# A change to a kernel

A Trainium2 kernel in raw Bass. Each change is traced through the code before it is run; then its result is given, and at the end why.

## The inputs

From the reference program:

~~~python
D_MODEL = 1024
BATCH = 1
SEQ = 256
DEPTH = 4
CHUNK = 64
N_MIXERS = 3
HEAD_DIM = 64
N_HEADS = D_MODEL // HEAD_DIM
D_FF = -(-8 * D_MODEL // (3 * 256)) * 256
RMS_EPS = 1e-6
ROPE_THETA = 10000.0
RW_DECAY_LORA = max(32, int(round(1.8 * D_MODEL ** 0.5 / 32)) * 32)
RW_AAA_LORA = max(32, int(round(1.8 * D_MODEL ** 0.5 / 32)) * 32)
RW_MV_LORA = max(32, int(round(1.3 * D_MODEL ** 0.5 / 32)) * 32)
RW_GATE_LORA = max(32, int(round(0.6 * D_MODEL ** 0.8 / 32)) * 32)
RW_GN_EPS = HEAD_DIM * 1e-5
SB_QBLOCK = 128
DS_TOPK_MAX = 256
DS_IDX_HEADS = 8
DS_IDX_DIM = 64
DS_QBLOCK = CHUNK
DS_IN_WIDTH = 3 * D_MODEL + DS_IDX_HEADS * DS_IDX_DIM + DS_IDX_DIM + DS_IDX_HEADS
N_RWKV = (DEPTH + 2) // 3
N_SB = (DEPTH + 1) // 3
N_DSA = DEPTH // 3
DEPTH_2 = 2
N_HEADS_A = 8
N_HEADS_B = 8
D_A = N_HEADS_A * HEAD_DIM
D_B = N_HEADS_B * HEAD_DIM
D_MIX = D_A + D_B
D_IN = 4 * D_A + 4 * D_B
DILATED_PATTERNS = ((128, 1), (512, 4), (2048, 16))
MOBA_BLOCK = 256
def setup_inputs(seed=0):
    out = dict(first_inputs(seed))
    for name, value in second_inputs(seed + 1).items():
        if name != "x":
            out[name + "_2"] = value
    return out
def setup_inputs(seed=0):
    import zlib
    import numpy as np
    out = dict(_drawn_inputs(seed))
    spreads = {}
    factors = {'norm_mix': 2.905,
     'norm_ffn': 3.805,
     'rw_w1': 8.0,
     'rw_w2': 8.0,
     'rw_a0': 3.064,
     'rw_v0': 8.0,
     'rw_v1': 3.494,
     'rw_v2': 3.455,
     'rw_k_k': 5.496,
     'rw_k_a': 3.096,
     'rw_ln_w': 7.155,
     'rw_ln_b': 6.515,
     'ds_q_norm': 8.0,
     'ds_k_norm': 8.0,
     'pre_norm_gain_2': 3.163,
     'post_norm_gain_2': 19.067,
     'b_ada_2': 3.278}
    for name, (base, spread) in spreads.items():
        noise = np.random.default_rng([zlib.crc32(name.encode()), seed]).standard_normal(out[name].shape)
        drawn = base * np.exp(spread * noise) if base else spread * noise
        out[name] = jnp.asarray(drawn.astype(out[name].dtype))
    for name, factor in factors.items():
        out[name] = (out[name] * factor).astype(out[name].dtype)
    return out
~~~

## The kernel

This version passes the check below. Parts that the changes do not touch are left out, as marked.

~~~python
from contextlib import ExitStack
import numpy as np
import concourse.bass as bass
from concourse import mybir
ALU = mybir.AluOpType
ACT = mybir.ActivationFunctionType
F32 = mybir.dt.float32
F32R = mybir.dt.float32r
I32 = mybir.dt.int32
AX_X = mybir.AxisListType.X
P = 128
D = 1024
S = 256
# ... lines 14 to 25 left out
def const_table():
# ... lines 27 to 33 left out
    add("ones1024", np.full((P, P), 1.0 / D))
# ... lines 35 to 42 left out
    add("eye", sc == tc)
    for m in (1, *LEVELS):
        add(f"low{m}", (sc // (2 * m) == tc // (2 * m)) & (sc % (2 * m) >= m) & (tc % (2 * m) < m))
# ... lines 46 to 64 left out
    kept = sum(a.shape[1] for _, a in parts)
# ... lines 66 to 81 left out
    off, at = {}, 0
# ... lines 83 to 85 left out
    return np.ascontiguousarray(np.concatenate([a for _, a in parts], 1)), off, kept
# ... lines 87 to 91 left out
    def up(self, name, *keys):
        self.n[name] += 1
        for k in keys:
            self.value[name, k] = self.n[name]
        return self.sems[name], 1
# ... lines 97 to 100 left out
    def at(self, name, key):
        return self.sems[name], 1 if self.rehearsal else self.value[name, key]
# ... lines 103 to 105 left out
def build(nc, A, out_ap, OFF, NCONST):
    ctx = ExitStack()
    with ctx:
# ... lines 109 to 118 left out
        BUF = {}
        with ExitStack() as over:
            H_, X_ = (over.enter_context(nc.sbuf_tensor(n_, [P, 2, 2048], F32R)) for n_ in ("HH", "XH"))
            E_ = over.enter_context(nc.sbuf_tensor("XE", [P, 2, 14 * 256], F32R))
        HH, HL, XH, XL, XHe, XLe = (t[:, i, :] for t in (H_, X_, E_) for i in range(2))
# ... lines 124 to 138 left out
        book = Book({n: sem(f"s_{n}") for n in ("unit", "mm", "hi", "act", "lo", "dve", "pool")})
        up, at, mark = book.up, book.at, book.mark
# ... lines 141 to 156 left out
        def low8(m):
            return C(f"low{m}").bitcast(I32).unsqueeze(1).to_broadcast([P, 8, HD])
        def q8(ap):
            return ap.rearrange("p (q t) -> p q t", q=8)
        def GR(i):
            return BUF[i][:, :].rearrange("p (j r q t) -> p j r q t", j=2, r=2, q=8)
        def GQ(i):
            return BUF[i][:, :].rearrange("p (j q h t) -> p j q h t", j=2, q=8, h=2)
# ... lines 165 to 248 left out
        cur, bank_of, bank_free = {}, {}, {}
        def PS(*key):
            return PSB[bank_of[key]]
        def bank(e, key, *free):
            i = cur["first"] + cur["bank"] % (8 - cur["first"])
            cur["bank"] += 1
            for ev in bank_free.get(i, ()):
                e.wait_ge(*at(*ev))
            bank_free[i], bank_of[key] = free, i
            return PSB[i]
        def kept_bank(e, i, key, *free):
            for ev in bank_free.get(i, ()):
                e.wait_ge(*at(*ev))
            bank_free[i], bank_of[key] = free, i
            return PSB[i]
        def kept_pair(e, r, key, *free):
# ... lines 265 to 268 left out
            bank_of[key] = 2 * r
            return PS2[r]
        def bank_pair(e, key, *free):
            if cur["bank"] % 2:
                cur["bank"] += 1
            for i in (cur["bank"] % 8, cur["bank"] % 8 + 1):
# ... lines 275 to 277 left out
            bank_of[key] = cur["bank"] % 8
            cur["bank"] += 2
            return PS2[bank_of[key] // 2]
        def twin(key):
            o = PS2[bank_of[key] // 2]
            return o[:, :, 0:S], o[:, :, S:2 * S]
        def barrier(e, me, name, others=("mm", "unit", "act", "dve", "pool")):
            mark(me, name)
            if me == "mm":
                mark("unit", name)
            for o in others:
                if o != me and not (me == "mm" and o == "unit"):
                    e.wait_ge(*at(o, name))
        def next_units(kt):
            k = 0
            while k < kt:
                u = cur["unit"]
                cur["unit"] += 1
# ... lines 296 to 300 left out
        def fm_unit(e, key, o, kt, k0, kn, u, src, ready):
# ... lines 302 to 314 left out
            i.then_inc(*up("unit", *([key] if k0 + kn == kt else [])))
# ... lines 316 to 319 left out
        def wide_block(e, key, kt, src, ready, *free):
            o = bank_pair(e, key, *free)
            for k0, kn, u in next_units(kt):
# ... lines 323 to 333 left out
                i.then_inc(*up("unit", *([key] if k0 + kn == kt else [])))
        def tm_block(e, key, src, ready, *free):
            o = bank(e, key, *free)
            for k0, kn, u in next_units(KD):
# ... lines 338 to 350 left out
                i.then_inc(*up("unit", *([key] if k0 + kn == KD else [])))
        def raw_piece(e):
            j = raw_pieces[cur["raw"]]
            cur["raw"] += 1
            e.wait_ge(s_raw[j % RAW], landed[j])
            return j, raw[:, j % RAW, :]
        def hi(e, count=2):
            for u in range(cur["hi"], min(cur["hi"] + count, len(units))):
                j, k0, kn = units[u]
                e.wait_ge(s_raw[j % RAW], landed[j])
                if u >= UNITS:
                    e.wait_ge(book.sems["unit"], u - UNITS + 1)
                e.activation(wh[:, u % UNITS, 0:kn * 256], raw[:, j % RAW, k0 * 256:(k0 + kn) * 256], ACT.Copy).then_inc(*up("hi"))
                cur["hi"] = u + 1
        def lo(e, count=2):
            for u in range(cur["lo"], min(cur["lo"] + count, len(units))):
# ... lines 367 to 369 left out
                if u >= UNITS:
                    e.wait_ge(book.sems["unit"], u - UNITS + 1)
                e.tensor_tensor(wl[:, u % UNITS, 0:kn * 256], raw[:, j % RAW, k0 * 256:(k0 + kn) * 256],
                                wh[:, u % UNITS, 0:kn * 256].bitcast(F32), ALU.subtract).then_inc(*up("lo"))
                cur["lo"] = u + 1
# ... lines 375 to 438 left out
        def sync_program(e):
# ... lines 440 to 450 left out
            def ada_after(i):
                if i < 3:
                    return ("mm", ("sb", 0)), ("unit", ("sb", 0))
# ... lines 454 to 457 left out
                if 10 <= i < 12:
                    return (("unit", ("sb", "v", 3)),)
                return (("mm", ("ffn", 1)),)
            for j in range(len(plan)):
# ... lines 462 to 469 left out
                if j == first_piece["ffn", 0] + RAW + 3:
                    for engine in ("mm", "unit", "act", "dve", "pool"):
                        e.wait_ge(*at(engine, ("ffn", 0)))
                    e.dma_start(pos_i, A["positions_2"].to_broadcast([P, S])).then_inc(s_pos, 16)
                if j == first_piece["ffn", 2] + RAW + 3:
                    for engine in ("mm", "unit", "act", "dve", "pool"):
# ... lines 476 to 481 left out
                if j in tables:
                    stage, dst, name, width = tables[j]
                    for engine in ("mm", "unit", "act", "dve", "pool"):
# ... lines 485 to 495 left out
                if j == first_piece["ds out"] + RAW + 1:
                    for i in range(16, 20):
                        if i == 16:
                            e.wait_ge(*at("dve", ("ds", "norm k", 3)))
                        elif i == 18:
                            e.wait_ge(*at("unit", ("ds", "v", 3)))
# ... lines 502 to 505 left out
                if j == hy0 + 5:
                    for engine in ("mm", "unit", "act", "dve", "pool"):
# ... lines 508 to 576 left out
        def pe_ffn(e, layer):
            h = both(H_)
            mark("mm", ("ffn", layer))
            mark("unit", ("ffn", layer))
# ... lines 581 to 606 left out
            q.then_inc(*up("mm", ("ada block", 2 * t), ("ada block", 2 * t + 1), ("ada", t)))
        def pe_mod(e, t):
            o = bank(e, ("mod", t), ("dve", ("mod", t)))
            e.wait_ge(*at("act", ("ada", t)))
            e.matmul(o[:, 0:4], ada_rows(t), C("sel"), start=True, stop=True,
                     skip_group_check=True).then_inc(*up("mm", ("mod", t)))
        def pe_to_tm(e, key, src, j):
            for g in range(2):
                o = bank(e, (*key, g), ("act", (*key, g)))
                for u in range(4):
                    i = e.transpose(o[:, u * 128:u * 128 + 128], src[:, 4 * g + u, j * 128:j * 128 + 128], ident)
                i.then_inc(*up("mm", (*key, g)))
        def pe_rwkv(e, layer, n):
            h, sq = FM(0), FM(6)
            if n:
                pe_rms(e, ("rms w", n), None, ("f", layer - 1))
            def full(m, p, g):
                src = parts_of(*((HH, HL), (XH, XL))[p])
                fm_block(e, ("full", n, m, g), KD, src, [[("dve", ("xml", n, m, k // 2))] for k in range(KD)] if g == 0 else None,
                         ("dve", ("vmix", n, g)) if n and m == 2 else ("act", ("full", n, m, g)))
            def block_halves(m, p, g):
                key, free = ("full", n, m, g), ("dve", ("vmix", n, g)) if n and m == 2 else ("act", ("full", n, m, g))
                ready = [[("dve", ("xml", n, m, k // 2))] for k in range(KD)] if g == 0 else None
                o = kept_bank(e, 0, key, free)
                for k0, kn, u in next_units(KD):
                    fm_unit(e, key, o, KD, k0, kn, u, parts_of(*((HH, HL), (XH, XL))[p]), ready)
                    yield
            pe_lora(e, ("wa", n), down, down_mixed, 0, 128, h, ("dve", ("lora", n, 3)), ("dve", ("lora", n, 4)))
            pe_lora(e, ("g", n), down, down_mixed, 128, 256, h, ("dve", ("lora", n, 5)))
            e.wait_ge(s_lora_up, 32 * (n + 1))
            e.wait_ge(*at("act", ("wa", n)))
            for g in range(4):
                o = bank(e, ("w2", n, g), ("act", ("w2", n, g)))
                q = bank(e, ("a2", n, g), ("act", ("a2", n, g)))
                for m in range(2):
                    c = slice(g * 256 + m * P, g * 256 + m * P + P)
                    i = e.matmul(o[:, m * S:(m + 1) * S], lora_up[0:64, c], lor[0:64, :], start=True, stop=True, skip_group_check=True)
                    if m:
                        i.then_inc(*up("mm", ("w2", n, g)))
                    i = e.matmul(q[:, m * S:(m + 1) * S], lora_up[64:128, c], lor[64:128, :], start=True, stop=True, skip_group_check=True)
                i.then_inc(*up("mm", ("a2", n, g)))
            def key_norm(g):
                o = bank(e, ("kn", n, g), ("act", ("kn", n, g)))
                e.wait_ge(*at("act", ("kksq", n, g)))
                e.matmul(o[:, :], C("bones"), sq[:, 2 * g:2 * g + 2, :], start=True, stop=True, skip_group_check=True).then_inc(*up("mm", ("kn", n, g)))
            for g in range(4):
                full(1, 0, g)
            if n == 0:
                pe_late_rows(e)
            full(0, 1, 0)
            full(0, 1, 1)
            for g in range(4):
                key_norm(g)
            tw = 32 + 32 * n
            o = bank(e, ("gt", n), ("act", ("gt", n)))
            e.wait_ge(*at("dve", ("lora tail", n)))
            for k in range(KD):
                e.wait_ge(*at("dve", ("h", n, k)))
# ... lines 665 to 670 stand in the diff
            e.matmul(o[0:tw, 1:S], ident[0:2 * tw, tw:2 * tw], lor[0:2 * tw, 0:S - 1], start=False, stop=True,
# ... lines 672 to 678 stand in the diff
                by = "act" if kind == "bp" else "dve"
                os = [bank(e, (kind, n, j, par), (by, (kind, n, j, par))) for par in range(2)]
                for p_ in range(8):
                    if p_ % 4 == 0:
                        e.wait_ge(*at("dve", ({"kp": "K", "br": "R", "kr": "R"}.get(kind, "PB"), n, p_ // 4)))
                    for b in range(2):
                        tk = slice(j * P + 64 * b, j * P + 64 * b + 64)
                        for par in range(2):
                            i = e.matmul(os[par][half(b), p_ * HD:p_ * HD + HD], L[half(par), p_, tk], Rr[half(par), p_, tk],
                                         start=True, stop=True, skip_group_check=True)
                            if p_ == 7 and b == 1:
                                i.then_inc(*up("mm", (kind, n, j, par)))
            def product(o, j, par, L, Rr, accumulate=False):
                for p_ in range(8):
                    for a in range(2):
                        i = e.matmul(o[half(a), p_ * HD:p_ * HD + HD], L[half(a), j, par, p_, :], Rr(a, p_),
                                     start=not accumulate or p_ == 0, stop=not accumulate, skip_group_check=True)
                return i
            def tile_of(b, j, par):
                return lambda a, p_: b[half(a), j, par, p_, :]
            groups = [(j, par) for j in range(2) for par in range(2)]
            def quarters(key, m, j, L, Rr, by):
                os = [bank(e, (key, n, m, j, a), (by, (key, n, m, j, a))) for a in range(2)]
                for q in range(8):
                    for b in range(2):
                        for a in range(2):
                            i = e.matmul(os[a][half(b), q * HD:q * HD + HD], L[half(a), j, q, b, :], Rr[half(a), j, q, b, :],
                                         start=True, stop=True, skip_group_check=True)
                            if q == 7 and b == 1:
                                i.then_inc(*up("mm", (key, n, m, j, a)))
            def turned(m, j):
                for r in range(2):
                    o = bank(e, ("turn", n, m, j, r), ("act", ("turn", n, m, j, r)))
                    for q in range(4):
                        i = e.transpose(o[:, q * P:q * P + P], BUF[6][:, (8 * j + 4 * r + q) * P:(8 * j + 4 * r + q) * P + P], ident)
                    i.then_inc(*up("mm", ("turn", n, m, j, r)))
            def first_products(m):
                for j in range(2):
                    for a in range(2):
                        e.wait_ge(*at("act", ("bp", n, j, a)))
                        e.wait_ge(*at("dve", ("low", n, m // 2, j, a)))
                    quarters("xs", m, j, At, T, "dve" if m == 32 else "act")
                for j in range(2):
                    turned(m // 2, j)
            def second_products(m):
                for j in range(2):
                    for a in range(2):
                        e.wait_ge(*at("dve" if m == 32 else "act", ("xs", n, m, j, a)))
                        e.wait_ge(*at("act", ("turn", n, m // 2, j, a)))
                    if m == 32:
                        quarters("tt", m, j, Xw, Tw, "act")
                    else:
                        quarters("low", m, j, Tw, X1, "dve")
            def value_rates():
                e.wait_ge(*at("act", ("gv", n)))
                e.wait_ge(s_v2, 16)
                for g in range(4):
                    o = bank(e, ("v2", n, g), ("act", ("v2", n, g)))
                    for m in range(2):
                        c = slice(g * 256 + m * P, g * 256 + m * P + P)
# ... lines 739 to 752 stand in the diff
                next(values)
                second_products(LEVELS[g])
                if n and g == 0:
                    value_rates()
                next(values)
            first_products(32)
            for j in range(2):
                gram("kp", j, Kp, Pm)
            for j in range(2):
                pe_to_tm(e, ("pTM", n, j), Pm, j)
            second_products(32)
            cur["first"], cur["bank"] = 0, bank_of["tt", n, 32, 1, 1] + 1
            e.wait_ge(*at("dve" if n else "act", ("vmix", n, 3) if n else ("full", n, 2, 3)))
            for j in range(2):
                pe_to_tm(e, ("V", n, j), v_, j)
            for j in range(2):
                gram("br", j, Bt_, R_)
            for j in range(2):
                pe_to_tm(e, ("bTM", n, j), Bt_, j)
            for j, par in groups:
                e.wait_ge(*at("act", ("V", n, j, 1)))
                e.wait_ge(*at("dve", ("kp", n, j, par)))
                o = bank(e, ("G", n, j, par), ("act", ("G", n, j, par)))
                hd = lambda p_: (2 * p_ + par) * HD
                product(o, j, par, Lk, lambda a, p_: V[half(a), j, hd(p_):hd(p_) + HD]).then_inc(*up("mm", ("G", n, j, par)))
            for j in range(2):
                pe_to_tm(e, ("kTM", n, j), Kp, j)
            for j in range(2):
                gram("kr", j, Kp, R_)
            for g in range(4):
                o = bank(e, ("term", n, g), ("act", ("term", n, g)))
                e.wait_ge(*at("dve", ("term", n, g // 2)))
                e.matmul(o[:, :], C("bones"), term[:, 2 * g:2 * g + 2, :], start=True, stop=True, skip_group_check=True).then_inc(*up("mm", ("term", n, g)))
            for j in range(2):
                os = [bank(e, ("tp", n, j, a), ("act", ("tp", n, j, a))) for a in range(2)]
                e.wait_ge(*at("act", ("pTM", n, j, 1)))
                for par in range(2):
                    e.wait_ge(*at("act", ("tt", n, 32, j, par)))
                for p_ in range(8):
                    for par in range(2):
                        hd = (2 * p_ + par) * HD
                        for a in range(2):
                            i = e.matmul(os[a][half(par), p_ * HD:p_ * HD + HD], pTM[half(a), j, hd:hd + HD], Tt[half(a), j, par, p_, :],
                                         start=True, stop=True, skip_group_check=True)
                            if p_ == 7 and par == 1:
                                i.then_inc(*up("mm", ("tp", n, j, a)))
            jg, g2 = raw_piece(e)
            def gate(g):
                o = bank(e, ("gate", n, g), ("dve", ("term gated", n, g)), ("act", ("gate", n, g)))
                for m in range(2):
                    c = (2 * g + m) * P
                    e.matmul(o[:, m * S:(m + 1) * S], g2[:, c:c + P], sg[:, 0, :], start=True, stop=False, skip_group_check=True)
                    i = e.matmul(o[:, m * S:(m + 1) * S], g2[:, D + c:D + c + P], sg[:, 1, :], start=False, stop=True, skip_group_check=True)
                i.then_inc(*up("mm", ("gate", n, g), *([("raw", jg)] if g == 3 else [])))
            def u_bank(c, par):
                return PS("u", n, c // 2, par)
            def own_values(j):
                for par in range(2):
                    o = bank(e, ("u", n, j, par), ("act" if par == 0 else "dve", ("un", n, 2 * j + 1, par)))
                    e.wait_ge(*at("act", ("G", n, j, par)))
                    product(o, j, par, Tt, tile_of(Lk, j, par), True).then_inc(*up("mm", ("u", n, 2 * j, par)))
# ... lines 814 to 862 left out
            def u_tile(j, a, par, p_):
                return Un[half(a), j, par, p_, :]
# ... lines 865 to 875 left out
            def centred(t):
                for m in range(2):
                    if t == 0 and m == 1:
                        cur["bank"] += 2
# ... lines 880 to 913 left out
            cur["bank"] += 1
# ... lines 915 to 919 left out
        def pe_stickbreak(e, layer):
            mark("mm", ("sb", 0))
            mark("unit", ("sb", 0))
            mark("mm", ("tables", "sb"))
            mark("unit", ("tables", "sb"))
            cur["first"] = 4
            q_, k_, V = FM(1), FM(4), TM(5)
            h = parts_of(HH, HL)
# ... lines 928 to 1015 left out
            cur["first"] = 0
            pe_out_proj(e, layer, parts_of(XH, XL), [[("dve", ("ol", layer, k // 2))] for k in range(KD)])
            pe_mod(e, 5)
        def pe_softmax_attn(e, L, q_, k_, V):
# ... lines 1020 to 1053 left out
            cur["bank"] += 3
# ... lines 1055 to 1059 left out
        def pe_dsa(e, layer):
            mark("mm", ("ds", 0))
            mark("unit", ("ds", 0))
# ... lines 1063 to 1066 left out
            mark("unit", ("tables", "ds"))
            h = parts_of(HH, HL)
# ... lines 1069 to 1071 left out
            i = bank_of["ds", "rt"] = bank_of["rms d", 0]
# ... lines 1073 to 1129 left out
            cur["bank"] += 1
        def pe_hybrid(e, layer):
# ... lines 1132 to 1143 left out
            mark("unit", ("tables", L))
            h = parts_of(HH, HL)
            def block(name, g, engine="dve"):
                first = (name, g) == ("q", 0)
                (tm_block if name == "v" else fm_block_8)(e, (L, name, g), h, [[("dve", (L, "hl", k))] for k in range(KD)] if first else None,
# ... lines 1149 to 1257 left out
        def act_rstd(e, key):
            e.wait_ge(*at("mm", key))
            e.activation(rstd[:, :], PSB[bank_of[key]][:, 0:S], ACT.Ln, bias=bias_eps).then_inc(*up("act", (key, "ln")))
# ... lines 1261 to 1269 left out
        def act_add_x(e, tag, layer, gain):
            log_and_exp(e)
            key = "o" if tag == "o" else "d"
            for g in range(4):
                count = 6 if tag == "f" else 2
                hi(e, count if g < 3 else count - 2)
                if tag == "f" and g < 3:
                    e.wait_ge(*at("unit", ("d", layer, g)))
                    e.wait_ge(*(at("dve", ("d", layer, g - 2)) if g > 1 else at("dve", ("ac", layer, 9 + g))))
                    e.activation(two(BUF[6][:, (g % 2) * 512:(g % 2) * 512 + 512]), twin(("d", layer, g))[1], ACT.Copy).then_inc(*up("act", ("d rest", layer, g)))
                if gain is not None:
                    name, a = gain
                    e.wait_ge(*at("dve", (key, layer, g)))
                    for k in (2 * g, 2 * g + 1):
                        e.activation(FR(HH)[:, k, :], X[:, k, :], ACT.Copy, scale=col(name, k, a)).then_inc(*up("act", ("xh", tag, layer, k)))
# ... lines 1285 to 1310 left out
        def act_ffn(e, layer):
# ... lines 1312 to 1314 left out
            def rest(key, i, dst):
                e.wait_ge(*at("unit", (key, layer, i)))
                e.activation(two(dst), twin((key, layer, i))[1], ACT.Copy).then_inc(*up("act", (key + " rest", layer, i)))
            def rounded(i):
                act_split(e, act_[i % 2], hs(2 * i, 2)[0], ("ac", layer, i), ("hh", layer, i))
            for i in range(11):
# ... lines 1321 to 1323 left out
                else:
                    rounded(i - 1)
# ... lines 1326 to 1338 left out
            rounded(10)
# ... lines 1340 to 1342 left out
        def act_rwkv(e, layer, n):
# ... lines 1344 to 1347 left out
            def rounded(m, hi_, g, *free):
                for ev in free:
                    e.wait_ge(*at(*ev))
                e.wait_ge(*at("dve", ("xm", n, m, g)))
                e.activation(pair(hi_, g), mix_slot(g), ACT.Copy).then_inc(*up("act", ("xmh", n, m, g)))
            def prepare(m, hi_):
                for g in range(4):
                    rounded(m, hi_, g)
            def evac(m, g, dst):
                e.wait_ge(*at("unit", ("full", n, m, g)))
                i = e.activation(dst[:, 2 * g:2 * g + 2, :], two(PS("full", n, m, g)[:, :]), ACT.Copy)
                if m == 1:
                    e.wait_ge(*at("mm", ("g", n)))
                    for u in range(2):
                        i = e.activation(kk[:, 2 * g + u, :], PS("full", n, m, g)[:, u * S:u * S + S], ACT.Copy, scale=col("rw_k_k", 2 * g + u, n))
                i.then_inc(*up("act", ("full", n, m, g)))
# ... lines 1364 to 1373 left out
            if n:
                prepare(1, HH)
# ... lines 1376 to 1380 left out
            if n == 0:
                prepare(1, HH)
            hi(e)
            e.wait_ge(*at("mm", ("g", n)))
            e.activation(sg[:, 0, :], PS("g", n)[:, 0:S], ACT.Sigmoid).then_inc(*up("act", ("g", n)))
            for g in range(4):
                sigmoids("w2", g, "rw_w0", cum, n)
                sigmoids("a2", g, "rw_a0", a_, n)
            def key_squares(g):
                e.wait_ge(*at("act", ("full", n, 1, g)))
                e.activation(sq[:, 2 * g:2 * g + 2, :], kk[:, 2 * g:2 * g + 2, :], ACT.Square).then_inc(*up("act", ("kksq", n, g)))
            def key_norm(g):
                x = sq[:, 2 * g:2 * g + 2, :]
                e.wait_ge(*at("mm", ("kn", n, g)))
                e.activation(x, two(PS("kn", n, g)[:, :]), ACT.Relu, scale=2.0 ** 20, bias=bias_max).then_inc(*up("act", ("kn", n, g)))
                e.wait_ge(*at("act", ("kn", n, g)))
                e.activation(x, x, ACT.Ln, bias=bias_least).then_inc(*up("act", ("rn1", n, g)))
            def key_norm_exp(hf):
                x = sq[:, 4 * hf:4 * hf + 4, :]
                e.wait_ge(*at("act", ("rn1", n, 2 * hf + 1)))
                e.activation(x, x, ACT.Exp, scale=-0.5, bias=bias10).then_inc(*up("act", ("rn", n, hf)))
            hi(e)
            evac(1, 0, k_)
            prepare(0, XH)
            hi(e)
            log_and_exp(e)
            W, Wi = FM(10), cum
            e.wait_ge(*at("dve", ("cum", n)))
            e.activation(W, cum, ACT.Exp, scale=-edec).then_inc(*up("act", ("W", n)))
            hi(e)
            e.wait_ge(*at("act", ("W", n)))
            e.activation(Wi, cum, ACT.Exp, scale=edec).then_inc(*up("act", ("Wi", n)))
            key_squares(0)
            hi(e)
            for g in range(1, 4):
                evac(1, g, k_)
                key_squares(g)
            e.preload_act_table_set("natural_log")
            hi(e)
            evac(0, 0, R_)
            for g in range(4):
                key_norm(g)
            log_and_exp(e)
            key_norm_exp(0)
            key_norm_exp(1)
            def clear(j):
                e.wait_ge(*at("dve", ("rn read", n, j)))
                e.activation(BUF[6][:, j * 1024:j * 1024 + 1024].rearrange("p (q t) -> p q t", t=HD),
                             C("eye").unsqueeze(1).to_broadcast([P, 16, HD]), ACT.Copy, scale=-1.0).then_inc(*up("act", ("minus eye", n, j)))
            tw = 32 + 32 * n
            e.wait_ge(*at("mm", ("gt", n)))
            e.wait_ge(*at("mm", ("a2", n, 3)))
            e.activation(lor[0:2 * tw, :], PS("gt", n)[0:2 * tw, 0:S], ACT.Copy).then_inc(*up("act", ("gt", n)))
            hi(e)
            evac(0, 1, R_)
            clear(0)
            clear(1)
            hi(e)
            evac(0, 2, R_)
            e.wait_ge(*at("mm", ("gv", n)))
# ... lines 1441 to 1452 stand in the diff
                e.wait_ge(*at("mm", key))
                e.activation(dst, PS(*key)[:, :], ACT.Copy, scale=scale).then_inc(*up("act", key))
            def to_tm(key, dst):
                for g in range(2):
                    copy_out((*key, g), dst[:, g * 512:g * 512 + 512])
            def quarters_out(key, m, j, dst, scale=1.0):
                for a in range(2):
                    e.wait_ge(*at("mm", (key, n, m, j, 1)))
                    e.activation(dst[:, j, :, a, :], q8(PS(key, n, m, j, a)[:, :]), ACT.Copy, scale=scale).then_inc(*up("act", (key, n, m, j, a)))
            def turned(m):
                for j in range(2):
                    for r in range(2):
# ... lines 1465 to 1470 stand in the diff
                if g == 0:
                    evac(0, 3, R_)
                elif n == 0:
                    evac(2, g - 1, v_)
                for j in range(2):
                    quarters_out("xs", LEVELS[g], j, X1)
                turned(LEVELS[g] // 2)
                if g == 2:
                    e.wait_ge(*at("mm", ("gv", n)))
                    e.wait_ge(*at("dve", ("PB", n, 1)))
                    e.activation(BUF[0][:, :].rearrange("p (q t) -> p q t", t=HD), C("eye").unsqueeze(1).to_broadcast([P, 32, HD]),
                                 ACT.Copy).then_inc(*up("act", ("eye", n)))
                hi(e, 1)
                if n and g == 0:
                    for q in range(4):
                        sigmoids("v2", q, "rw_v0", vmix, 0)
            hi(e, 1)
            if n == 0:
                evac(2, 3, v_)
            turned(16)
            log_and_exp(e)
            for j in range(2):
                to_tm(("pTM", n, j), pTM[:, j, :])
            for j in range(2):
                quarters_out("tt", 32, j, Tn, -1.0)
            for j in range(2):
                to_tm(("V", n, j), V[:, j, :])
            for j in range(2):
                to_tm(("bTM", n, j), bTM[:, j, :])
            for j, par in groups:
                copy_out(("G", n, j, par), Lk[:, j, par, :])
            for j in range(2):
                to_tm(("kTM", n, j), kTM[:, j, :])
            for g in range(4):
                e.wait_ge(*at("mm", ("term", n, g)))
                e.activation(term[:, 2 * g:2 * g + 2, :], two(PS("term", n, g)[:, :]), ACT.Copy).then_inc(*up("act", ("term", n, g)))
            for j in range(2):
                for a in range(2):
                    e.wait_ge(*at("mm", ("kTM", n, 1, 1)))
                    copy_out(("tp", n, j, a), TP[:, 2 * j + a, :])
            def negate_u(c):
                j, a = c // 2, c % 2
                if c == 0:
                    e.wait_ge(*at("mm", ("tt", n, 32, 1, 1)))
                e.wait_ge(*at("mm", ("u", n, c, 0)))
                e.activation(Un[half(a), j, 0, :], PS("u", n, j, 0)[half(a), :], ACT.Copy, scale=-1.0).then_inc(*up("act", ("un", n, c, 0)))
            def y_out(c):
                e.wait_ge(*at("mm", ("y", n, c)))
                e.activation(Y[:, :, c * HD:c * HD + HD], q8(PS("y", n, c)[:, :]), ACT.Copy).then_inc(*up("act", ("y", n, c)))
            def gate(g):
                e.wait_ge(*at("mm", ("gate", n, g)))
                for m in range(2):
                    i = e.activation(FM(7)[:, 2 * g + m, :], PS("gate", n, g)[:, m * S:m * S + S], ACT.Copy, scale=col("rw_ln_w", 2 * g + m, n))
                i.then_inc(*up("act", ("gate", n, g)))
            def squares(t):
                for m in range(2):
                    if t:
# ... lines 1528 to 1565 left out
        def act_stickbreak(e, layer):
# ... lines 1567 to 1584 left out
            def rounded(g):
                e.wait_ge(*at("dve", ("sb", "o", 2 * g + 1)))
                e.activation(pair(XH, g), O[:, 2 * g:2 * g + 2, :], ACT.Copy).then_inc(*up("act", ("oh", layer, g)))
# ... lines 1588 to 1606 left out
            rounded(0)
            rounded(1)
            act_ada(e, 3)
            weights(3)
            rounded(2)
            act_ada(e, 4)
            rounded(3)
# ... lines 1614 to 1640 left out
        def act_dsa(e, layer):
# ... lines 1642 to 1655 left out
            def values(i):
                hi(e)
                e.wait_ge(*at("unit", ("ds", "v", i)))
# ... lines 1659 to 1696 left out
        def act_hybrid(e, layer):
# ... lines 1698 to 1701 left out
            for k in range(KD):
                e.wait_ge(*at("dve", (L, "h", k)))
                e.activation(FR(HH)[:, k, :], hf[:, k, :], ACT.Identity, bias=mod[:, layer, k:k + 1]).then_inc(*up("act", (L, "hh", k)))
# ... lines 1705 to 1707 left out
            def value_block(g):
                e.wait_ge(*at("unit", (L, "v", g)))
                e.activation(V[:, :, g * 256:g * 256 + 256], PS(L, "v", g)[:, :].rearrange("p (j c) -> p j c", j=2), ACT.Copy).then_inc(*up("act", (L, "v", g)))
            def block(name, g, dst, f=ACT.Copy):
                e.wait_ge(*at("unit", (L, name, g)))
# ... lines 1713 to 1898 left out
        def dve_add_x(e, tag, layer, gain):
            key = "o" if tag == "o" else "d"
            for g in range(4):
# ... lines 1902 to 1909 left out
                else:
                    e.wait_ge(*at("unit", (key, layer, g)))
                    e.tensor_tensor(xs, xs, two(PS(key, layer, g)[:, :]), ALU.add).then_inc(*up("dve", (key, layer, g)))
                if gain is not None:
                    name, a = gain
                    for k in (2 * g, 2 * g + 1):
                        e.wait_ge(*at("act", ("xh", tag, layer, k)))
                        i = e.scalar_tensor_tensor(out=FR(HL)[:, k, :], in0=X[:, k, :], scalar=col(name, k, a), in1=FR(HH)[:, k, :].bitcast(F32),
# ... lines 1918 to 1964 left out
        def dve_rwkv(e, layer, n):
# ... lines 1966 to 1981 left out
            def prepare(m, hl, *free):
                def rest(g):
                    dve_lo_part(e, mix_slot(g), (pair(hl[0], g), pair(hl[1], g)), ("act", ("xmh", n, m, g)), ("xml", n, m, g))
                for ev in free:
                    e.wait_ge(*at(*ev))
                for g in range(4):
                    e.wait_ge(*at("dve", ("step", n, g)))
                    e.wait_ge(*at("act", ("d0", n, g)))
                    if g >= 2:
                        e.wait_ge(*at("dve", ("xml", n, m, g - 2)))
# ... lines 1992 to 1999 left out
            def new_key(g):
                c = slice(2 * g, 2 * g + 2)
                e.wait_ge(*at("act", ("a2", n, g)))
                e.wait_ge(*at("dve", ("k2", n, g - 2) if g >= 2 else ("xml", n, 0, 2 + g)))
# ... lines 2004 to 2008 left out
                e.wait_ge(*at("act", ("full", n, 1, g)))
# ... lines 2010 to 2020 left out
                e.wait_ge(*now("dve"))
                e.tensor_tensor(p4[:, c, :, 1:HD], k4[:, c, :, 1:HD], w4[:, c, :, 0:HD - 1], ALU.mult).then_inc(*up("dve", ("decayed", n, hf)))
            def erase_and_write(hf):
                c = slice(4 * hf, 4 * hf + 4)
                e.wait_ge(*at("act", ("rn", n, hf)))
                e.wait_ge(*at("dve", ("decayed", n, hf)))
                e.tensor_tensor(kk[:, c, :], kk[:, c, :], rn[:, c, :], ALU.mult)
                e.tensor_tensor(a_[:, c, :], a_[:, c, :], rn[:, c, :], ALU.mult).then_inc(*up("dve", ("rn read", n, hf), ("PB", n, hf)))
            def key_decay(hf):
                c = slice(4 * hf, 4 * hf + 4)
                e.wait_ge(*at("dve", ("k2", n, 2 * hf + 1)))
                e.tensor_tensor(Wi[:, c, :], k_[:, c, :], Wi[:, c, :], ALU.mult).then_inc(*up("dve", ("K", n, hf)))
            def read_decay(hf):
                c = slice(4 * hf, 4 * hf + 4)
                e.wait_ge(*at("act", ("full", n, 0, 2 * hf + 1)))
                e.tensor_copy(wc[:, c, :], w4[:, c, :, HD - 1]).then_inc(*up("dve"))
                e.wait_ge(*now("dve"))
                e.tensor_tensor(W[:, c, :], R_[:, c, :], W[:, c, :], ALU.mult).then_inc(*up("dve", ("R", n, hf)))
            def own_term(hf):
                e.wait_ge(*at("dve", ("R", n, hf)))
                for k in range(4 * hf, 4 * hf + 4):
                    i = e.scalar_tensor_tensor(out=term[:, k, :], in0=R_[:, k, :], scalar=col("rw_r_k", k, n), in1=k_[:, k, :], op0=ALU.mult, op1=ALU.mult)
                i.then_inc(*up("dve", ("term", n, hf)))
            def value_mix(g):
                c = slice(2 * g, 2 * g + 2)
                v = two(PS("full", n, 2, g)[:, :])
                e.wait_ge(*at("unit", ("full", n, 2, g)))
                e.wait_ge(*at("act", ("v2", n, g)))
                e.tensor_tensor(vf[:, c, :], vf[:, c, :], v, ALU.subtract).then_inc(*up("dve"))
                e.wait_ge(*now("dve"))
                e.tensor_tensor(vf[:, c, :], vf[:, c, :], vmix[:, c, :], ALU.mult).then_inc(*up("dve"))
                e.wait_ge(*now("dve"))
                e.tensor_tensor(vf[:, c, :], vf[:, c, :], v, ALU.add).then_inc(*up("dve", ("vmix", n, g)))
            prepare(1, (HH, HL))
            def running_sums():
                for k in range(KD):
                    e.wait_ge(*at("act", ("w2", n, k // 2)))
                    e.tensor_tensor_scan(cum[:, k, :], C("scan"), cum[:, k, :], 0.0, ALU.mult, ALU.add).then_inc(*up("dve", *([("cum", n)] if k == 7 else [])))
            lo(e, 2 if n else 4)
            if n == 0:
                e.wait_ge(s_rest, 16)
            running_sums()
            lo(e)
            prepare(0, (XH, XL), ("dve", ("xml", n, 1, 3)))
            lo(e)
            new_key(0)
            lo(e)
            if n == 0:
                dve_lora_tail(e, 0)
                dve_late_rows(e)
            lo(e)
            new_key(1)
            decayed(0)
            new_key(2)
            new_key(3)
            decayed(1)
            lo(e)
# ... lines 2078 to 2083 stand in the diff
            Y = FM(6)
# ... lines 2085 to 2096 stand in the diff
                        e.wait_ge(*at("mm", (key, n, m, j, 1)))
                        e.copy_predicated(dst[:, j, :, a, :], low8(m), q8(PS(key, n, m, j, a)[:, :])).then_inc(*up("dve", (key, n, m, j, a)))
            lo(e)
            lo(e, 1)
            for g in range(4):
                lo(e, 1)
                level("low", LEVELS[g], T)
                lo(e, 1)
                if g == 0:
                    key_decay(0)
                    key_decay(1)
                if g == 1:
                    read_decay(0)
                    read_decay(1)
                if g > 1:
                    own_term(g - 2)
                if n:
                    value_mix(g)
            lo(e, 1)
            e.wait_ge(*at("act", ("eye", n)))
            level("xs", 32, Xw)
            for j, par in groups:
                masked("kp", j, par, Lk, "mU")
            for j, par in groups:
                masked("br", j, par, BR, "mUi")
            for j, par in groups:
                masked("kr", j, par, KR, "mUi")
            def negate_u(c):
                j, a = c // 2, c % 2
                e.wait_ge(*at("mm", ("u", n, c, 1)))
                e.tensor_scalar(Un[half(a), j, 1, :], PS("u", n, j, 1)[half(a), :], -1.0, None, ALU.mult).then_inc(*up("dve", ("un", n, c, 1)))
            def next_state(c):
                e.wait_ge(*at("mm", ("s", n, c)))
                o = q8(PS("s", n, c)[:, :])
                w = wc[:, :, c:c + 1].to_broadcast([P, 8, HD])
                if c == 0:
                    e.tensor_tensor(state[:, :, :], o, w, ALU.mult).then_inc(*up("dve", ("new", n, c), ("state", n, c)))
                else:
                    e.tensor_tensor(state[:, :, :], state[:, :, :], o, ALU.add).then_inc(*up("dve", ("new", n, c)))
                    e.wait_ge(*at("dve", ("new", n, c)))
                    e.tensor_tensor(state[:, :, :], state[:, :, :], w, ALU.mult).then_inc(*up("dve", ("state", n, c)))
            def gate_term(g):
                e.wait_ge(*at("pool", ("term", n)))
                e.wait_ge(*at("act", ("gate", n, g)))
                for m in range(2):
                    k = 2 * g + m
                    i = e.scalar_tensor_tensor(out=term[:, k, :], in0=term[:, k, :], scalar=col("rw_ln_b", k, n),
                                               in1=PS("gate", n, g)[:, m * S:m * S + S], op0=ALU.add, op1=ALU.mult)
                i.then_inc(*up("dve", ("term gated", n, g)))
            e.wait_ge(*at("mm", ("tt", n, 32, 1, 1)))
            gw = FM(7)
            def weighted(t, g):
                c = slice(2 * g, 2 * g + 2)
                o = PS("cen", n, t, g // 2)[:, g % 2 * S:g % 2 * S + S]
                e.wait_ge(*at("mm", ("cen", n, t, g // 2)))
                e.wait_ge(*at("act", ("gate", n, g)))
                if g % 2 == 0:
# ... lines 2154 to 2163 left out
            def rest_y(t, g):
                tk = slice(t * P, t * P + P)
                dve_lo_part(e, Y[:, 2 * g:2 * g + 2, tk], tuple(pair(x, g)[:, :, tk] for x in (XH, XL)), ("act", ("yh", n, t, g)),
                            ("yl", n, g) if t else ("yl first", n, g))
# ... lines 2168 to 2207 left out
        def dve_stickbreak(e, layer):
# ... lines 2209 to 2213 left out
            def block(name, g):
                dst, scale = (q_, 0.125) if name == "q" else (k_, 1.0)
                e.wait_ge(*at("unit", ("sb", name, g)))
                e.scalar_tensor_tensor(out=dst[:, 2 * g:2 * g + 2, :], in0=two(PS("sb", name, g)[:, :]), scalar=scale, in1=rb,
                                       op0=ALU.mult, op1=ALU.mult).then_inc(*up("dve", ("sb", name, g)))
            def value_block(g):
                e.wait_ge(*at("unit", ("sb", "v", g)))
# ... lines 2221 to 2292 left out
        def dve_rope(e, key, slot, sin, m, *free):
# ... lines 2294 to 2297 left out
            e.tensor_tensor(tw, PSB[bank_of[key]][:, 0:m * S].rearrange("p (k t) -> p k t", k=m),
                            sin.unsqueeze(1).to_broadcast([P, m, S]), ALU.mult).then_inc(*up("dve", key))
        def dve_modulated_input(e, L, layer):
            hf = FM(7)
            def rest(k):
                e.wait_ge(*at("act", (L, "hh", k)))
                e.scalar_tensor_tensor(out=FR(HL)[:, k, :], in0=hf[:, k, :], scalar=mod[:, layer, k:k + 1], in1=FR(HH)[:, k, :].bitcast(F32),
# ... lines 2305 to 2312 left out
        def dve_dsa(e, layer):
# ... lines 2314 to 2347 left out
            def block(name, g, dst):
                e.wait_ge(*at("unit", ("ds", name, g)))
# ... lines 2350 to 2412 left out
        def dve_hybrid(e, layer):
# ... lines 2414 to 2425 left out
            def block(name, g, dst, slot):
                o = two(PS(L, name, g)[:, :])
                e.wait_ge(*at("unit", (L, name, g)))
# ... lines 2429 to 2569 left out
        def pool_rwkv(e, layer, n):
            term, v_ = FM(4), FM(13)
            for g in range(4):
                c = slice(2 * g, 2 * g + 2)
                e.wait_ge(*at("act", ("term", n, g)))
                e.wait_ge(*at("dve" if n else "act", ("vmix", n, 3) if n else ("full", n, 2, 3)))
# ... lines 2576 to 2581 left out
        def pool_rope(e, key, xs, cos, m):
            slot = cur["rope"] % 4
            cur["rope"] += 1
# ... lines 2585 to 2590 left out
        def pool_dsa(e, layer):
# ... lines 2592 to 2598 left out
            cur["rope"] = 0
# ... lines 2600 to 2624 left out
        def begin(rehearsal):
            book.begin(rehearsal)
            cur.update(bank=0, first=0, unit=0, raw=0, hi=0, lo=0, rope=0)
# ... lines 2628 to 2634 left out
        def _(e):
            tensor_program(e)
        @block.scalar
        def _(e):
            scalar_program(e)
        @block.vector
        def _(e):
            vector_program(e)
        @block.gpsimd
        def _(e):
            gpsimd_program(e)
        @block.sync
        def _(e):
# ... lines 2648 to 2668 left out
~~~

## The check

Each version is built for the chip and then run in the instruction-level simulator with its race detector on. The run must end, and the outputs must be finite and agree with the reference within bounds. A version can fail by a data race, a semaphore race, a deadlock, NaN or inf, wrong values, a read of memory that it has not written, or a refusal by the build. The simulator fills memory that was never written with NaN and refuses most reads of bytes that still belong to an earlier tile. The race detector takes semaphore waits and drains, with what follows from them, as order. Queue order serves between TensorE's matmuls and transposes, except in the row-tile case below; on another engine it does not order a compute instruction's write after an earlier compute instruction's read, whatever the distance. It also counts as data races, when nothing orders them, two engines on one PSUM bank and 32-partition quadrant, reads included; two matmuls from different row tiles of one tiling mode into one bank and quadrant; and two Pool instructions in which different Q7 cores both read or both write the same 16 partitions, the cores being counted from each operand's start partition. A wait on an engine's compute instruction covers its earlier compute instructions. Most reads of SBUF or PSUM bytes last written under another tensor's name are refused, padding included.

## Change 1, to the kernel above

~~~diff
--- before.py
+++ after.py
@@ -665,6 +665,7 @@
                 i = e.matmul(o[0:2 * tw, 0:S], tail[:, k, 0:2 * tw], h[:, k, :], start=k == 0, stop=k == KD - 1, skip_group_check=True)
             i.then_inc(*up("mm", ("gt", n)))
             full(0, 1, 2)
+            cur["bank"] += cur["bank"] % 8 == 0
             o = bank(e, ("gv", n), ("act", ("gv", n)))
             e.wait_ge(*at("act", ("gt", n)))
             e.matmul(o[0:tw, 0:S], ident[0:2 * tw, 0:tw], lor[0:2 * tw, :], start=True, stop=False, skip_group_check=True)
@@ -672,7 +673,7 @@
                      skip_group_check=True).then_inc(*up("mm", ("gv", n)))
             R_, Kp, v_, Bt_, Pm, term = FM(10), FM(7), FM(13), FM(8), FM(9), FM(4)
             V, pTM, bTM, kTM = TM(2), TM(3), TM(1), TM(8)
-            T, Tw, X1, Xw, At = GQ(6), GQ(12), GQ(11), GQ(0), GQ(1)
+            T, Tw, X1, Xw, At = GQ(6), GQ(12), GQ(1), GQ(0), GQ(11)
             Tt, Lk, KR, BR, Un = GR(12), GR(14), GR(11), GR(9), GR(0)
             TP = BUF[5][:, :].rearrange("p (c q t) -> p c q t", c=4, q=8)
             def gram(kind, j, L, Rr):
@@ -739,14 +740,13 @@
                         i = e.matmul(o[:, m * S:(m + 1) * S], v2_up[:, c], lor[32:64, :], start=True, stop=True, skip_group_check=True)
                     i.then_inc(*up("mm", ("v2", n, g)))
             last_read = block_halves(0, 1, 3)
-            cur["first"], cur["bank"] = 1, bank_of["full", n, 0, 2]
+            cur["first"], cur["bank"] = 1, bank_of["gv", n]
             for j in range(2):
                 gram("pb", j, Pm, Bt_)
-            next(last_read)
+            for _ in last_read:
+                pass
             for j in range(2):
                 gram("bp", j, Bt_, Pm)
-            for _ in last_read:
-                pass
             for g in range(4):
                 first_products(LEVELS[g])
                 values = block_halves(2, 0, g)
@@ -1441,12 +1441,10 @@
             e.activation(sg[0:32, 1, :], PS("gv", n)[0:32, 0:S], ACT.Sigmoid).then_inc(*up("act", ("gv", n)))
             if n:
                 e.activation(lor[32:64, :], PS("gv", n)[32:64, 0:S], ACT.Copy).then_inc(*up("act", ("gv", n)))
-            for g in range(4):
-                rounded(2, HH, g, ("unit", ("full", n, 1, 3)))
             term, V = FM(4), TM(2)
             Y, pTM, bTM, kTM = FM(6), TM(3), TM(1), TM(8)
-            Lk, Un, Tt, At = (BUF[b][:, :].rearrange("p (j r x) -> p j r x", j=2, r=2) for b in (14, 0, 12, 1))
-            X1, Tn = GQ(11), GQ(12)
+            Lk, Un, Tt, At = (BUF[b][:, :].rearrange("p (j r x) -> p j r x", j=2, r=2) for b in (14, 0, 12, 11))
+            X1, Tn = GQ(1), GQ(12)
             TP = BUF[5][:, :].rearrange("p (c x) -> p c x", c=4)
             groups = [(j, par) for j in range(2) for par in range(2)]
             def copy_out(key, dst, scale=1.0):
@@ -1465,6 +1463,9 @@
                         copy_out(("turn", n, m, j, r), Tt[:, j, r, :])
             for j, par in groups:
                 copy_out(("bp", n, j, par), At[:, j, par, :])
+            for g in range(4):
+                rounded(2, HH, g, ("unit", ("full", n, 1, 3)))
+            e.wait_ge(*at("dve", ("xml", n, 2, 3)))
             hi(e, 1)
             for g in range(4):
                 hi(e, 1)
@@ -2078,6 +2079,12 @@
             erase_and_write(0)
             erase_and_write(1)
             lo(e)
+            groups = [(j, par) for j in range(2) for par in range(2)]
+            for j, par in groups:
+                e.wait_ge(*at("act", ("minus eye", n, j)))
+                e.wait_ge(*at("mm", ("pb", n, j, par)))
+                e.copy_predicated(q8(BUF[6][:, (2 * j + par) * 512:(2 * j + par) * 512 + 512]), low8(1),
+                                  q8(PS("pb", n, j, par)[:, :])).then_inc(*up("dve", ("pb", n, j, par), ("low", n, 1, j, par)))
             prepare(2, (HH, HL), ("unit", ("full", n, 1, 3)), ("dve", ("k2", n, 3)))
             BR, KR, Lk, Un = (BUF[b][:, :].rearrange("p (j r x) -> p j r x", j=2, r=2) for b in (9, 11, 14, 0))
             T, Xw = GQ(6), GQ(0)
@@ -2085,12 +2092,6 @@
             def masked(kind, j, par, dst, name):
                 e.wait_ge(*at("mm", (kind, n, j, par)))
                 e.tensor_tensor(q8(dst[:, j, par, :]), q8(PS(kind, n, j, par)[:, :]), bc8(name), ALU.mult).then_inc(*up("dve", (kind, n, j, par)))
-            groups = [(j, par) for j in range(2) for par in range(2)]
-            for j, par in groups:
-                e.wait_ge(*at("act", ("minus eye", n, j)))
-                e.wait_ge(*at("mm", ("pb", n, j, par)))
-                e.copy_predicated(q8(BUF[6][:, (2 * j + par) * 512:(2 * j + par) * 512 + 512]), low8(1),
-                                  q8(PS("pb", n, j, par)[:, :])).then_inc(*up("dve", ("pb", n, j, par), ("low", n, 1, j, par)))
             def level(key, m, dst):
                 for j in range(2):
                     for a in range(2):
~~~

### Trace

1. The diff by hunk.
 - PE, before `gv`: `cur["bank"] += cur["bank"] % 8 == 0` moves that allocation off bank 0.
 - PE: `X1` becomes GQ(1), `At` becomes GQ(11).
 - PE: the gram ring restarts from `bank_of["gv", n]`; both halves of `last_read` now precede `bp`.
 - ACT: the same buffer swap; the four `rounded(2, HH, g, ...)` move behind the `bp` copies, followed by a new wait on `("xml", n, 2, 3)`.
 - DVE: the `pb` predicated copies and `groups` move ahead of `prepare(2, ...)`.

2. Banks. With first=0, `gv` takes y = bank%8, and the skip makes y one of 1..7. Next, first=1 gives 1 + y%7: y=1 gives 2, y=6 gives 7, y=7 gives 1. So `pb` takes the four banks after y, and `bp` three more, then one repeat. For y=1: `pb` 2,3,4,5; `bp` 6,7,1,2. The third `bp` waits for act `gv`, the fourth for dve `("pb", n, 0, 0)`. ACT issues `gv` before the `bp` copies, and DVE's `pb` copy needs only `minus eye` and mm `pb`. No cycle.

3. Bank 0 for `last_read`. `kept_bank(e, 0, key, free)` waits for the old owner's free event. The preceding visible owners are `full` 0..2, `kn` and `gt`, whose events come from ACT evacuations standing before the `bp` copies: `evac(0, 2, R_)` is the last. `gv` never owns it now. The ring over 1..7 leaves it alone, so no same-bank conflict arises.

4. Does the early second half of `last_read` starve? A block has two units (`next(values)` is called twice), so eight blocks use units 0 to 15. ACT's visible `hi(e)` calls before `bp`: eight, hence units 0..15 even with no lead. DVE's visible `lo` for n=0 before `pb`: 4 + six times 2 = 16, also enough. For n=1 it is 2 + 12 = 14, so a lead of two is needed from earlier stages. `lo(e, 2 if n else 4)` fits such a lead, but the lines that make it are left out. A shortage would be a real cycle: `prepare(2)` needs `xmh`, which ACT now issues after `bp`. This remains a residual risk.

5. Cycle check of the new order. DVE: `pb`, then `prepare(2)`. ACT: `bp`, `rounded`, wait `xml`. PE: `pb`, `last_read`, `bp`. The `bp` copies need mm `bp`, which needs `last_read` and dve `pb`; neither needs `xm`. Then `rounded(2,...)` waits `xm`, DVE's `xml` waits `xmh`, and ACT waits `xml(2,3)` last, after all four `xmh`. Interleaving g=0..3 works, since slot reuse at g=2 needs `xml(0)`, which needs only `xmh(0)`. It closes.

6. First level. `first_products(2)` waits on act `bp` and dve `low`; both come. `values` at g=0 takes bank 0, waiting for act `("full", n, 0, 3)`: `evac(0, 3, R_)` in ACT's g=0 trip, before `xs`, and its unit has been issued by then. DVE's `lo(e)` and `lo(e, 1)` follow `prepare(2)` and give the value units. No cycle.

7. BUF[1] as `X1`. ACT writes it in `quarters_out("xs", ...)`, after `rounded(2)` and the `xml(2,3)` wait, so any use by `prepare(2)` is over. PE reads after act `xs`. At the next level, mm `xs` follows the former `low` on PE, covering the overwrite. `bTM` (TM(1)) is written after mm `bTM`, later than `second_products(16)`.

8. BUF[11] as `At`. Written after mm `bp`, read by `xs` products through m=32; `KR` overwrites it after mm `kr`, later on PE. Is an older reader still alive? Formerly BUF[11] was first written after mm `xs`, which implied `prepare(2)` had finished; now `bp` does not imply it. Should `mix_slot` or the step buffer lie in 11, this would race. Those definitions are left out; printed names place Kp, Bt_, Pm, R_, v_ in 7, 8, 9, 10, 13, and none in 11.

9. Ordering lost by moving `pb`: dve `low` no longer implies that `prepare(2)` is done, so ACT's writes to BUF[12] in `turned` would lose it. The new `e.wait_ge(*at("dve", ("xml", n, 2, 3)))` restores it for all ACT writes after it. `eye` into BUF[0] at g=2 is behind it too. DVE's `copy_predicated` on BUF[6] waits on `minus eye`, as formerly. The operands keep their engines and memories.

10. HH: `rounded` keeps its wait on unit `full(1,3)`, and the value blocks wait on `xml(2)`. XH and XL are still read by `last_read`.

11. Weighing: no fault is met in the printed lines. The riskiest new access is ACT's early `At` write into BUF[11], whose prior tenant is unseen; the later writes are closed by the `xml(2,3)` wait. The lead of `lo` at n=1 is the second doubt. The forecast is a pass.

Verdict before the run: it passes the check (chance of passing: 69 in 100).

### Result

The version passed the check.

## Why change 1 passed

A near version failed with a data race:

~~~text
RaceCondition: Single-core race (core 0)
WRITE(B12) without proper synchronization with prior op READ(B12) which is DVE instruction #117, but this WRITE is only synchronized with DVE instructions through #116.
Prior Instruction I-20063 : DVE TensorTensor wait:S[s_act]>=63 out=[dt.float32r@HH_set+3072:[[4096, 128], [1, 512]]] in=[dt.float32@B12_set:[[2048, 128], [1, 512]], dt.float32@HH_set+1024:[[4096, 128], [1, 512]]] op=AluOpType.subtract  update:S[s_dve]++1
Current Instruction I-16459 : ACT Activation wait:S[s_mm]>=37 out=[dt.float32@B12_set:[[2048, 128], [1, 512]]] in=[dt.float32@ps2_set+512:[[1024, 128], [1, 512]], 0, 1, 0] func=ActivationFunctionType.Copy  update:S[s_act]++1
~~~

From that version to this one:

~~~diff
--- before.py
+++ after.py
@@ -674,5 +674,5 @@
             R_, Kp, v_, Bt_, Pm, term = FM(10), FM(7), FM(13), FM(8), FM(9), FM(4)
             V, pTM, bTM, kTM = TM(2), TM(3), TM(1), TM(8)
-            T, Tw, X1, Xw, At = GQ(6), GQ(12), GQ(11), GQ(0), GQ(5)
+            T, Tw, X1, Xw, At = GQ(6), GQ(12), GQ(1), GQ(0), GQ(11)
             Tt, Lk, KR, BR, Un = GR(12), GR(14), GR(11), GR(9), GR(0)
             TP = BUF[5][:, :].rearrange("p (c q t) -> p c q t", c=4, q=8)
@@ -744,9 +744,8 @@
             for j in range(2):
                 gram("pb", j, Pm, Bt_)
-            next(last_read)
+            for _ in last_read:
+                pass
             for j in range(2):
                 gram("bp", j, Bt_, Pm)
-            for _ in last_read:
-                pass
             for g in range(4):
                 first_products(LEVELS[g])
@@ -1445,6 +1444,6 @@
             term, V = FM(4), TM(2)
             Y, pTM, bTM, kTM = FM(6), TM(3), TM(1), TM(8)
-            Lk, Un, Tt, At = (BUF[b][:, :].rearrange("p (j r x) -> p j r x", j=2, r=2) for b in (14, 0, 12, 5))
-            X1, Tn = GQ(11), GQ(12)
+            Lk, Un, Tt, At = (BUF[b][:, :].rearrange("p (j r x) -> p j r x", j=2, r=2) for b in (14, 0, 12, 11))
+            X1, Tn = GQ(1), GQ(12)
             TP = BUF[5][:, :].rearrange("p (c x) -> p c x", c=4)
             groups = [(j, par) for j in range(2) for par in range(2)]
@@ -1467,4 +1466,5 @@
             for g in range(4):
                 rounded(2, HH, g, ("unit", ("full", n, 1, 3)))
+            e.wait_ge(*at("dve", ("xml", n, 2, 3)))
             hi(e, 1)
             for g in range(4):
~~~

The easiest place to break was scratch reuse. The kernel before the change ran `prepare(2, (HH, HL), ...)` on DVE ahead of the `pb` copies. PE waits for `("low", n, 1, j, par)`, so its `xs` and turn products, and the ACT copies after them, implied that `prepare(2)` had finished. Moving the `pb` copies ahead of `prepare(2, ...)` cuts that chain.

The new `e.wait_ge(*at("dve", ("xml", n, 2, 3)))` restores it: a wait on an engine's compute instruction covers its earlier compute instructions, so every later ACT write follows the last rounding remainder.

The near version lacks that line, and its message shows the loss. DVE #117 subtracts, reading `B12_set` and `HH_set+1024` and writing `HH_set+3072`. At 512 elements a pair, and HL starting at 2048, that is `dve_lo_part` for group 2. The unordered ACT Copy writes 512 elements at the start of `B12_set` from PSUM. That is likely the first `copy_out(("turn", n, m, j, r), Tt[:, j, r, :])`, with `Tt` in buffer 12. It was ordered only through DVE #116.

The deciding rule comes from the checker and the message: a cross-engine write needs a wait that covers the earlier read. The code supplies that wait.

The trace in hindsight. Step 9 decided it: it named the order lost by moving `pb`, buffer 12 in `turned`, and the wait that restores it. The counts recompute: eight `hi(e)` calls give 16 units, `lo` gives 16 for n=0 and 14 for n=1, and for y=1 the banks are 2 to 5, then 6, 7, 1, 2.

Steps 4 and 8 rested on left-out lines: the lead of `lo` at n=1, and the earlier tenant of buffer 11. The pass settles both for the simulator: no starvation, and no race on the early `At` write. Neither says anything about the chip.

To carry over. When a block on one engine is moved ahead of another, list the later writes on other engines that were ordered after the overtaken block only through the moved block's semaphore. Check that a wait on the overtaken block's last read now stands before the first of them.
